# A change to a kernel

A Trainium2 kernel in raw Bass. Each change is traced through the code before it is run; then its result is given, and at the end why.

## The inputs

From the reference program:

~~~python
D_MODEL = 1024
BATCH = 1
SEQ = 256
DEPTH = 1
DEC_BATCH = 8
DEC_SEQ = 16
PAST_LEN = 256
CHUNK = 64
S5_WIDTH = 512
S5_GROUP = 16
S5_GROUPS = S5_WIDTH // S5_GROUP
S5_STATE = 64
RET_HEADS = 4
RET_DK = 128
RET_DV = 256
RET_QK = RET_HEADS * RET_DK
RET_V = RET_HEADS * RET_DV
ROPE_BASE = 10000.0
MOE_GROUPS = 4
MOE_EXPERTS = 8
MOE_TOPK = 2
MOE_FF = 256
EPS = 1e-6
IN_SPLITS = (S5_WIDTH, RET_QK, RET_QK, RET_V, RET_V, D_MODEL, D_MODEL)
IN_WIDTH = S5_WIDTH + 2 * RET_QK + 2 * RET_V + 2 * D_MODEL
kernel_name = 'hybrid_s5_retention_hmoe_stream_step'
~~~

The reference program's inputs, by name, type and shape:

~~~text
x_prompt: float32 [1, 256, 1024]
x_sample: float32 [8, 16, 1024]
state_s5_re: float32 [1, 8, 32, 64]
state_s5_im: float32 [1, 8, 32, 64]
state_ret: float32 [1, 8, 4, 128, 256]
c_prompt: float32 [1, 1024]
c_sample: float32 [8, 1024]
w_ada: float32 [1, 1024, 6144]
b_ada: float32 [1, 6144]
norm1: float32 [1, 1024]
norm2: float32 [1, 1024]
w_in: float32 [1, 1024, 5632]
s5_a_re: float32 [1, 32, 64]
s5_a_im: float32 [1, 32, 64]
s5_log_dt: float32 [1, 32]
s5_b_re: float32 [1, 32, 64, 16]
s5_b_im: float32 [1, 32, 64, 16]
s5_c_re: float32 [1, 32, 16, 64]
s5_c_im: float32 [1, 32, 16, 64]
s5_d: float32 [1, 512]
s5_w_glu: float32 [1, 512, 512]
s5_b_glu: float32 [1, 512]
w_s5_out: float32 [1, 512, 1024]
w_ret_out: float32 [1, 1024, 1024]
w_out: float32 [1, 1024, 1024]
w_rg: float32 [1, 1024, 4]
b_rg: float32 [1, 4]
w_re: float32 [1, 4, 1024, 8]
b_re: float32 [1, 4, 8]
w1: float32 [1, 4, 8, 1024, 256]
w3: float32 [1, 4, 8, 1024, 256]
w2: float32 [1, 4, 8, 256, 1024]
final_norm: float32 [1024]
~~~

## The kernel

This version passes the check below. Parts that the changes do not touch are left out, as marked.

~~~python
import numpy as np
import concourse.bass as bass
from concourse import mybir
from contextlib import ExitStack
D = 1024
SEQ = 256
STREAMS = 8
FRAMES = 16
T = 3
NTOK = T * 128
KD = D // 128
S5W = 512
NST = 16
HEADS = 4
DK = 128
DV = 256
GROUPS = 4
EXPERTS = 8
NEXP = GROUPS * EXPERTS
FF = 256
EPS = 1e-6
NCOND = 1 + STREAMS
CHUNK = 64
PAST = 256
CAP = 64
PAIRS = NEXP // 2
MAXPASS = NTOK // CAP
META = 3
NO_ROW = 4096
LC = 4
NCH = NTOK // LC
NPC = SEQ // LC
V_DT, V_ARE, V_AIM, V_N1, V_N2, V_D, V_BG, V_BR = 0, 16, 32, 48, 56, 64, 68, 72
V_N = 73
C_ID, C_UP, C_ONE, C_IOTA, C_PAR, C_PAIR, C_REV, C_PT, C_HALF = 0, 128, 256, 384, 512, 544, 576, 608, 613
C_N = 616
R_ROPE, R_XI, R_KD, R_ZM = 0, 768, 832, 840
R_N = 848
# ... lines 39 to 82 left out
def build(nc, A):
    f32, i32, f32r = mybir.dt.float32, mybir.dt.int32, mybir.dt.float32r
    ALU, ACT, AX = mybir.AluOpType, mybir.ActivationFunctionType, mybir.AxisListType
    MUL, ADD, SUB = ALU.mult, ALU.add, ALU.subtract
    ctx = ExitStack()
    with ctx:
        def sem(name):
            return ctx.enter_context(nc.semaphore(name))
        WORDS = 53200
        WEIGHTS = 24576
        base = (nc.sbuf_base + 31) // 32 * 32
        mem = [ctx.enter_context(nc.sbuf_tensor("weights", [128, WEIGHTS], f32)),
               ctx.enter_context(nc.sbuf_tensor("working", [128, WORDS - WEIGHTS], f32))]
        def shaped(v, *shape):
            if len(shape) == 1:
                return v
            names = " ".join(f"d{i}" for i in range(len(shape)))
            return v.rearrange(f"p ({names}) -> p {names}", **{f"d{i}": s for i, s in enumerate(shape)})
        def at(off, *shape, dt=None):
            n = int(np.prod(shape))
            assert off + n <= WEIGHTS or WEIGHTS <= off and off + n <= WORDS, (off, shape)
            v = mem[0][:, off:off + n] if off < WEIGHTS else mem[1][:, off - WEIGHTS:off - WEIGHTS + n]
            if dt is not None:
                v = v.bitcast(dt)
            return shaped(v, *shape)
        def part_at(off, *shape):
            n = int(np.prod(shape))
            if (off, n) not in part_tensors:
                part_tensors[off, n] = nc.alloc_sbuf_tensor_at(f"parts{off}", [128, n], f32r, offset=base + 4 * off)
            return shaped(part_tensors[off, n][:, :], *shape)
        part_tensors = {}
        class Region:
            def __init__(self, start, end):
                self.next, self.end = start, end
            def __call__(self, *shape, dt=None):
                o = self.next
                self.next += int(np.prod(shape))
                assert self.next <= self.end, (self.next, self.end)
                return at(o, *shape, dt=dt)
        PANEL, RING = 4096, 5
        UP, DOWN = KD * 2 * FF, 2 * D
# ... lines 124 to 128 left out
        DEAD = keep.next
# ... lines 130 to 143 left out
        x_in = at(B0 + 3072, T, D)
# ... lines 145 to 153 left out
        h0 = early(2, NST, STREAMS)
# ... lines 155 to 163 left out
        U = work(NST, NCH)
# ... lines 165 to 177 left out
        def bt(i, r):
            v = bt_most[:, i // 2] if i < 12 else bt_last[:, i // 2 - 6]
            return v[:, 128 * (2 * (i % 2) + r):128 * (2 * (i % 2) + r) + 128]
# ... lines 181 to 231 left out
        slot = route(2, T)
# ... lines 233 to 246 left out
        def row_loads(n):
            return n // 3 + 1
# ... lines 249 to 252 left out
        LATER = (MAXPASS - 1) * PAIRS
# ... lines 254 to 259 left out
        wup = at(0, 2, 2, UP)
        wup2 = at(WORDS - 5 * D - 2 * UP, 2, UP)
        ups = [wup[:, 0], wup[:, 1], wup2]
        fnorm = at(WORDS - 5 * D - 2 * UP, D)
        wdown = at(4 * UP, 2, 2, DOWN)
        downs = [[wdown[:, 0, 0], wdown[:, 0, 1]], [wdown[:, 1, 0], wdown[:, 1, 1]],
                 [at(DEAD, DOWN), at(B0 + 2048, DOWN)]]
        def up_loads(n):
            return n // 3 + 1 + (n % 3 == 2)
        def down_loads(n):
            return (n // 3 + 1) * (1 + (n % 3 == 2))
        ps = [ctx.enter_context(nc.psum_tensor(f"bank{i}", [128, 512], f32)) for i in range(8)]
        n2_d = nc.dram_tensor("n2_rows", (NTOK, D), f32).ap()
        y_d = nc.dram_tensor("expert_rows", (2 * NTOK, D), f32).ap()
        full = [sem(f"bank{i}_full") for i in range(8)]
        free = [sem(f"bank{i}_free") for i in range(8)]
        act_own, dve_own, pool_own = sem("act_own"), sem("dve_own"), sem("pool_own")
        panel_in = [sem(f"panel_in{i}") for i in range(RING + 1)]
        names = ("const_in cond_in vecs_in x_in starts_in bb_in ct_in h0_in adab_in adab_later_in tables_in mask_in0 mask_in1 "
                 "s0_in0 s0_in1 s0_in2 x2_in fn_in ys_in0 ys_in1 ys_in2 "
                 "silu_c x_ssq x_ms x_rstd xn_ready scales1 scales3 prompt_xT prompt_x2T disc_exp expin_ready ang_ready disc_sin rotation_ready zeroed "
                 "skips_ready bb_ready ct_ready bst_ready bd_ready pq_ready diag_ready u_copied ada_read decay_ready rot_ready scanned h_ready z_ready oT_ready rope_done "
                 "qx_ready kd_ready kz_ready o_ssq o_ms o_rstd og_ready merged x2_ready "
                 "np_found n2_ssq n2_ms n2_rstd xn2_ready e_in_ready e_out_ready sel_ready records_ready later_records cval_ready cval2_ready "
                 "np_ready w_split w_high n1_high n1_split ada_in0 ada_in1 glu_in oT_split ogT_split mT_split up_in0 up_in1 up_in2 up_late0 up_late1 up_late2 h_half down_in0 down_in1 down_in2 gathered0 gathered1 gathered2 scattered0 scattered1 rows_out tr_done "
                 "xgT_ready h_done silu_ready hs_ready hTp_done hT_ready y_done y_copied gate_copied gidx_copied sidx_copied x3_ready y_summed y3_ssq y3_ms "
                 "y3_rstd yout_ready hf_out kv_out s0_out0 s0_out1 s0_out2 n2_out  y_out").split()
        S = {n: sem(n) for n in names}
        tally = {}
        class Own:
            def __init__(self, eng, own):
                self.eng, self.own = eng, own
            def __call__(self, ins, ready=None, frees=None):
                if frees is not None:
                    b, n = turns[frees]
                    ins.then_inc(free[b], 1)
                    self.eng.wait_ge(free[b], n)
                    return
                s = S[ready] if ready else self.own
                key = ready or id(s)
                tally[key] = tally.get(key, 0) + 1
                ins.then_inc(s, 1)
                self.eng.wait_ge(s, tally[key])
# ... lines 303 to 305 left out
        def turn(name, bank=None):
            if bank is None:
                bank = (0, 1, 2, 3, 7)[rotating[0] % 5]
                rotating[0] += 1
            if uses[bank]:
                nc.tensor.wait_ge(free[bank], uses[bank])
            uses[bank] += 1
            turns[name] = (bank, uses[bank])
            return ps[bank]
        def filled(ins, name):
            ins.then_inc(full[turns[name][0]], 1)
        def multiplied(eng, name):
            b, n = turns[name]
            eng.wait_ge(full[b], n)
            return ps[b]
        def copied(eng, name):
            b, n = turns[name]
            eng.wait_ge(free[b], n)
# ... lines 324 to 333 left out
        def panel(key, kt, width):
            return at(place[panel_at[key]] * PANEL, kt, width)
        def panel_high(key, kt, width):
            return part_at(high_place[key] * PANEL, kt, width)
        def panel_low(key, kt, width):
            return part_at(place[panel_at[key]] * PANEL, kt, width)
        def panel_arrived(eng, key):
            i = panel_at[key]
            eng.wait_ge(panel_in[place[i]], 16 * arrival[i])
        def last_users(i, words=None):
            lo, hi = words or (place[i] * PANEL, (place[i] + 1) * PANEL)
            found = {}
            for j in range(i):
                for q in [place[j]] + ([high_place[panels[j]]] if panels[j] in high_place else []):
                    if q * PANEL < hi and (q + 1) * PANEL > lo:
                        found[q] = j
            return sorted(set(found.values()))
        def released(eng, key):
            if key[0] == "ada" and key[2] < 3:
                eng.wait_ge(S["ada_read"], key[2] + 1)
            elif key[0] == "ada":
                multiplied(eng, ("ada", 0))
            else:
                multiplied(eng, last_turn[key])
        def high_place_free(eng, key):
            q = high_place[key]
            for j in last_users(panel_at[key], (q * PANEL, (q + 1) * PANEL)):
                released(eng, panels[j])
        def ada1_place(k):
            return (k + 1) % 2
# ... lines 364 to 366 left out
        def _(pe):
            mm = nc.tensor.matmul
            def transposes(name, pieces, bank=None):
                o = turn(name, bank)
                for off, n, m, piece in pieces:
                    ins = nc.tensor.transpose(o[0:n, off:off + m], piece, ident[0:m, 0:m])
                filled(ins, name)
# ... lines 374 to 401 left out
            def adaT(m, bank=None):
                copied(pe, ("ada", m))
                transposes(("adaT", m), [(128 * c, 128, 128, modrow[:, m, 128 * c:128 * c + 128]) for c in range(4)], bank)
# ... lines 405 to 417 left out
            def chan_gemm(name, wv, c, rhs, kt):
                o = turn(name)
                for k in range(kt):
                    ins = mm(o[:, 0:NTOK], wv[:, k, 128 * c:128 * c + 128], rhs[:, k, :], start=k == 0, stop=k == kt - 1)
                filled(ins, name)
            def prompt_transposes(name, of, g, bank=None):
                transposes((name, "P", g), [(256 * n + 128 * t, 128, 128, of[:, t, 128 * (2 * g + n):128 * (2 * g + n) + 128])
                                            for n in range(2) for t in range(2)], bank)
            def stream_transposes(name, of, g, bank=None):
                transposes((name, "S", g), [(128 * n, 128, 128, of[:, 2, 128 * (4 * g + n):128 * (4 * g + n) + 128])
                                            for n in range(4)], bank)
            def modulated(name, k):
                if k % 2 == 0:
                    pe.wait_ge(S[f"prompt_{name}"], k // 2 + 1)
                else:
                    copied(pe, (name, "P", k // 2))
                if k % 4 == 0:
                    copied(pe, (name, "S", k // 4))
            pe.wait_ge(S["const_in"], 16)
            pe.wait_ge(S["silu_c"], 1)
            for j in range(3):
# ... lines 439 to 449 left out
            def chunk_inputs(a):
                copied(pe, ("u", a))
                copied(pe, ("BT", 2 * a))
                copied(pe, ("BT", 2 * a + 1))
                for r in range(2):
                    o = turn(("bu", a, r), 5 + r)
                    for q in range(4):
                        ins = mm(o[:, NCH * q:NCH * q + NCH], bt(4 * a + q, r), U[:, 4 * a + q, :], start=True, stop=True)
                    filled(ins, ("bu", a, r))
# ... lines 459 to 489 left out
            def u_chunks(c, banks):
                wv = panel(("in", 0), KD, 512)
                o = [turn(("u", c + n), bank) for n, bank in enumerate(banks)]
                for k in range(KD):
                    if c == 0:
                        modulated("xT", k)
                    for n in range(2):
                        ins = mm(o[n][:, 0:NTOK], wv[:, k, 128 * (c + n):128 * (c + n) + 128], nT[:, k, :],
                                 start=k == 0, stop=k == KD - 1)
                        if k == KD - 1:
                            filled(ins, ("u", c + n))
                last_turn["in", 0] = ("u", c + 1)
            def b_transposes(first, last):
                pe.wait_ge(S["bst_ready"], 4)
                for g in range(first, last):
                    transposes(("BT", g), [(128 * n, 128, 128, bst[:, n % 2, 2 * g + n // 2].rearrange("p m c -> p (m c)"))
                                           for n in range(4)], 1 + g % 3)
# ... lines 507 to 514 left out
            def by_head(r, n):
                for h in range(HEADS):
                    transposes((n, h), [(128 * t, 128, 128, qk[:, r, t, 128 * h:128 * h + 128]) for t in range(T)])
            def scores(h):
                copied(pe, ("qT", h))
                copied(pe, ("kT", h))
                o = turn(("s", h))
                mm(o[:, 0:256], kT[:, h, 0:128], qT[:, h, 0:256], start=True, stop=True)
                mm(o[:, 256:384], kT[:, h, 128:256], qT[:, h, 128:256], start=True, stop=True)
                filled(mm(o[:, 384:512], kT[:, h, 256:384], qT[:, h, 256:384], start=True, stop=True), ("s", h))
# ... lines 525 to 599 left out
            def gate_row(name, m, v, hf, bank=None):
                o = turn((name, v, hf), bank)
                j = hf if m == 1 else 2 + hf
                filled(mm(o[:, :], spread[:, j, v, :], modrow[:, m, :], start=True, stop=True), (name, v, hf))
            pe.wait_ge(S["x2_in"], 16 * (T + 1))
            for v in range(2):
                for hf in range(2):
# ... lines 607 to 624 left out
            def back_to_rows(t):
                for hf in range(2):
                    transposes(("n2", t, hf), [(128 * c, 128, 128, nT[:, 4 * hf + c, 128 * t:128 * t + 128]) for c in range(4)])
            pe.wait_ge(S["tables_in"], 48)
            o = turn("router")
            for k in range(KD):
# ... lines 631 to 649 left out
            def stay_busy(n):
                for _ in range(n):
                    mm(ps[4][:, :], ident, const[:, 0:512], start=True, stop=True)
# ... lines 653 to 661 left out
            def records(name, ready, values, n, bank=None):
                pe.wait_ge(S[ready], 1)
                o = turn(name, bank)
                for j in range(2 * T):
                    ins = mm(o[:, 0:META * n], soh[:, j, :], values[:, j].rearrange("p c w -> p (c w)"),
                             start=j == 0, stop=j == 2 * T - 1)
                filled(ins, name)
# ... lines 669 to 674 left out
            for b in range(7):
                if uses[b]:
                    pe.wait_ge(free[b], uses[b])
            def rows_by_channel(t, u, again=False):
                i = 2 * t + u
                if again:
# ... lines 681 to 685 left out
                if not (isinstance(i, int) and i == 0):
                    pe.wait_ge(S["xgT_ready"], 2 * i)
                for k in range(KD):
                    ins = nc.tensor.transpose(ps[k // 4][:, 128 * (k % 4):128 * (k % 4) + 128],
                                              rows[:, 128 * k:128 * k + 128], ident)
                ins.then_inc(S["tr_done"], 1)
            def up(t, u, first=False, slot=None):
                i = 2 * t + u
                again = slot is not None
                loads = t + up_loads(PAIRS - 1 - 2 * u) - PAIRS // 2 + 1 if again else up_loads(i)
                if not again:
                    slot = i % 3
                pe.wait_ge(S["xgT_ready"], 2 * i + 2)
                if not first:
                    pe.wait_ge(S["hs_ready"], i - 1)
                for k in range(KD):
                    if k == 0:
                        pe.wait_ge(S[f"up_in{slot}"], 16 * loads)
                    if k == KD // 2:
                        ins.then_inc(S["h_half"], 1)
                        pe.wait_ge(S[f"up_late{slot}"], 16 * loads)
                    for e in range(2):
                        ins = mm(ps[2 + u][64 * e:64 * e + 64, :], xgT[:, u, k, 64 * e:64 * e + 64],
                                 ups[slot][:, e, 512 * k:512 * k + 512], start=k == 0, stop=k == KD - 1)
                ins.then_inc(S["h_done"], 1)
            def hidden_by_channel(t, u):
                i = 2 * t + u
                pe.wait_ge(S["hs_ready"], i + 1)
                if not (isinstance(i, int) and i == 0):
                    pe.wait_ge(S["hT_ready"], i)
                for k in range(2):
                    ins = nc.tensor.transpose(ps[4][:, 128 * k:128 * k + 128], hs[:, u, 128 * k:128 * k + 128], ident)
                ins.then_inc(S["hTp_done"], 1)
            def down(t, u, slot=None):
                i = 2 * t + u
                if slot is None:
                    pe.wait_ge(S[f"down_in{i % 3}"], 16 * down_loads(i))
                    slot = i % 3
                else:
                    pe.wait_ge(S[f"down_in{u}"], 16 * (t + down_loads(PAIRS - 1 - 2 * u) - PAIRS // 2 + 1))
                pe.wait_ge(S["hT_ready"], i + 1)
                if not (isinstance(i, int) and i == 0):
                    pe.wait_ge(S["y_copied"], 2 * i)
                for hf in range(2):
                    for k in range(2):
                        for e in range(2):
                            o_ = 1024 * k + 512 * hf
                            ins = mm(ps[5 + hf][64 * e:64 * e + 64, :], hT[:, u, k, 64 * e:64 * e + 64],
                                     downs[slot][e][:, o_:o_ + 512], start=k == 0, stop=k == 1)
                ins.then_inc(S["y_done"], 1)
            LAST = PAIRS // 2 - 1
            rows_by_channel(0, 0)
            up(0, 0, True)
            for i in range(1, PAIRS):
                rows_by_channel(i // 2, i % 2)
                hidden_by_channel((i - 1) // 2, (i - 1) % 2)
                down((i - 1) // 2, (i - 1) % 2)
# ... lines 743 to 755 left out
        def _(sp):
            for t in range(T):
                sp.dma_start(x_in[:, t, :], A["x"][t, :, :]).then_inc(S["x_in"], 16)
            sp.dma_start(bbpad, A["bb"]).then_inc(S["bb_in"], 16)
            def half_panel(m, k):
                return A["p_ada"][4 * m + k // 2, :, 2048 * (k % 2):2048 * (k % 2) + 2048]
            def ada1_load(k):
                if k < 2:
                    multiplied(sp, ("y", 3))
                else:
                    sp.wait_ge(S["ada_read"], 3 + k - 1)
                n = ada1_place(k)
                sp.dma_start(at(ada1_at[n], 2048), half_panel(1, k)).then_inc(S[f"ada_in{n}"], 16)
            def glu_load():
                sp.wait_ge(S["ada_read"], 3 + KD - 1)
                sp.dma_start(at(ada1_at[1], 2048), A["p_glu"][0, :, :]).then_inc(S["glu_in"], 16)
            def ada2_load(k):
                if k < 2:
                    sp.wait_ge(S["og_ready"], T * HEADS)
                    for r, n in enumerate((3, 3, 2)):
                        sp.wait_ge(S[f"s0_out{r}"], 16 * n)
                    sp.wait_ge(S["kv_out"], 16 * HEADS)
                else:
                    sp.wait_ge(S["ada_read"], 3 + KD - 1 + k - 1)
                sp.dma_start(at(ada2_at[k % 2], 2048), half_panel(2, k)).then_inc(S[f"ada_in{k % 2}"], 16)
            for i, key in enumerate(panels):
                for j in last_users(i):
                    released(sp, panels[j])
                if key == ("in", 9):
                    sp.wait_ge(S["oT_ready"], 4)
                    sp.wait_ge(S["hf_out"], 16)
                if key == ("in", 2):
                    multiplied(sp, ("BT", 7))
                    sp.wait_ge(S["bd_ready"], 1)
                if key == ("in", 0):
                    sp.dma_start(ctpad, A["ct"]).then_inc(S["ct_in"], 16)
                d = src[key[0]][4 * key[1] + key[2] if key[0] == "ada" else key[1], :, :]
                sp.dma_start(at(place[i] * PANEL, PANEL), d).then_inc(panel_in[place[i]], 16)
                if key == ("in", 1):
                    sp.wait_ge(S["bst_ready"], 4)
                    sp.dma_start(starts, A["c_starts"]).then_inc(S["starts_in"], 16)
                    sp.dma_start(h0, A["h0"]).then_inc(S["h0_in"], 16)
                    sp.dma_start(wr, A["w_router"]).then_inc(S["tables_in"], 16)
                    sp.dma_start(rec, A["c_rec"]).then_inc(S["tables_in"], 16)
                    sp.dma_start(rc, A["c_ret"]).then_inc(S["tables_in"], 16)
                if key in (("in", 5), ("in", 6)):
                    for k in ((0, 1), (2, 3, 4, 5))[key[1] - 5]:
                        ada1_load(k)
                if key == ("in", 7):
                    ada1_load(6)
                    ada1_load(7)
                    glu_load()
                if key == ("in", 10):
                    ada2_load(0)
# ... lines 810 to 816 left out
            FIRST, SECOND = slice(0, UP // 2), slice(UP // 2, UP)
            def free_place(lo, hi):
                for j in last_users(len(panels), (lo, hi)):
                    released(sp, panels[j])
            for u in range(2):
                free_place(u * 2 * UP, (u + 1) * 2 * UP)
                sp.dma_start(wup[:, u, :, FIRST], A["p_up"][u, :, :, FIRST]).then_inc(S[f"up_in{u}"], 16)
                sp.dma_start(wup[:, u, :, SECOND], A["p_up"][u, :, :, SECOND]).then_inc(S[f"up_late{u}"], 16)
                if u == 0:
                    sp.wait_ge(S["hf_out"], 16)
                free_place(4 * UP + u * 2 * DOWN, 4 * UP + (u + 1) * 2 * DOWN)
                sp.dma_start(wdown[:, u], A["p_down"][u, :, :, :]).then_inc(S[f"down_in{u}"], 16)
            def up_load(n):
                sp.wait_ge(S["h_half"], n - 2)
                sp.dma_start(ups[n % 3][:, :, FIRST], A["p_up"][n, :, :, FIRST]).then_inc(S[f"up_in{n % 3}"], 16)
                sp.wait_ge(S["h_done"], n - 2)
                sp.dma_start(ups[n % 3][:, :, SECOND], A["p_up"][n, :, :, SECOND]).then_inc(S[f"up_late{n % 3}"], 16)
            def down_load(n):
                sp.wait_ge(S["y_done"], n - 2)
                if n % 3 == 2:
                    for e in range(2):
                        sp.dma_start(downs[2][e], A["p_down"][n, :, e, :]).then_inc(S["down_in2"], 16)
                else:
                    sp.dma_start(wdown[:, n % 3], A["p_down"][n, :, :, :]).then_inc(S[f"down_in{n % 3}"], 16)
            multiplied(sp, ("g2", 1, 1))
            sp.wait_ge(S["n2_ssq"], T)
            sp.wait_ge(S["n2_out"], 16 * T)
            sp.dma_start(wup2[:, 1, FIRST], A["p_up"][2, :, 1, FIRST]).then_inc(S["up_in2"], 16)
            sp.dma_start(wup2[:, 1, SECOND], A["p_up"][2, :, 1, SECOND]).then_inc(S["up_late2"], 16)
            for g in range(4):
                copied(sp, ("x2T", "P", g))
            for g in range(2):
                copied(sp, ("x2T", "S", g))
            sp.dma_start(downs[2][0], A["p_down"][2, :, 0, :]).then_inc(S["down_in2"], 16)
            sp.wait_ge(S["gathered0"], 16)
            sp.dma_start(wup2[:, 0, FIRST], A["p_up"][2, :, 0, FIRST]).then_inc(S["up_in2"], 16)
            sp.dma_start(wup2[:, 0, SECOND], A["p_up"][2, :, 0, SECOND]).then_inc(S["up_late2"], 16)
            sp.wait_ge(S["records_ready"], 1)
            sp.dma_start(downs[2][1], A["p_down"][2, :, 1, :]).then_inc(S["down_in2"], 16)
            for n in range(3, PAIRS):
                up_load(n)
                down_load(n)
            sp.wait_ge(S["h_done"], PAIRS - 1)
            sp.dma_start(fnorm, A["final_norm"].partition_broadcast(128)).then_inc(S["fn_in"], 16)
            def load_again(t, m, u):
                sp.wait_ge(S["h_done"], 2 * t)
                sp.dma_start(wup[:, u, :, FIRST], A["p_up"][2 * m + u, :, :, FIRST]).then_inc(S[f"up_in{u}"], 16)
                sp.dma_start(wup[:, u, :, SECOND], A["p_up"][2 * m + u, :, :, SECOND]).then_inc(S[f"up_late{u}"], 16)
                sp.wait_ge(S["y_done"], 2 * t)
                sp.dma_start(wdown[:, u], A["p_down"][2 * m + u, :, :, :]).then_inc(S[f"down_in{u}"], 16)
            sp.wait_ge(S["np_ready"], 1)
            passes = sp.value_load(npi[0:1, 0:1], min_val=1, max_val=MAXPASS)
            with sp.If(passes > 1):
                with sp.Fori(PAIRS // 2, passes * (PAIRS // 2)) as t:
                    load_again(t, t % (PAIRS // 2), 0)
                    load_again(t, t % (PAIRS // 2), 1)
# ... lines 873 to 876 left out
        def _(act):
            run = Own(act, act_own)
            A_ = nc.scalar.activation
            cp = nc.scalar.copy
            act.dma_start(vecs[:, 0:V_N], A["vecs"]).then_inc(S["vecs_in"], 16)
            act.dma_start(condraw, A["condT"]).then_inc(S["cond_in"], 16)
            act.dma_start(const, A["c_keep"]).then_inc(S["const_in"], 16)
            act.dma_start(adab, A["b_ada"][0, :, :]).then_inc(S["adab_in"], 16)
            act.wait_ge(S["vecs_in"], 16)
            run(A_(disc[:, 0, :], vecs[:, V_DT:V_DT + NST], ACT.Exp), "disc_exp")
            act.wait_ge(S["expin_ready"], 1)
# ... lines 888 to 891 left out
            run(A_(disc[:, 6, :], disc[:, 4, :], ACT.Sin, scale=0.5), "disc_sin")
            act.wait_ge(S["cond_in"], 16)
            run(A_(condT, condraw, ACT.Silu), "silu_c")
            def compact(dst, src, ready):
                for par in range(2):
                    half = slice(64 * par, 64 * par + 64)
                    run(cp(dst[half], src[half, :, :, 16 * par:16 * par + 16]), ready)
            act.wait_ge(S["bb_in"], 16)
            compact(bbraw, bbpad, "bb_ready")
            act.wait_ge(S["x_in"], 16 * T)
            for t in range(T):
                run(A_(sqj, x_in[:, t, :], ACT.Square, accum_out=stat[:, t:t + 1]), "x_ssq")
# ... lines 904 to 907 left out
            for t in range(T):
                run(A_(x_in[:, t, :], x_in[:, t, :], ACT.Copy, scale=stat[:, 48 + t:49 + t]), "xn_ready")
            act.wait_ge(S["ct_in"], 16)
            compact(ctraw, ctpad, "ct_ready")
            def mod_columns(m):
                o = multiplied(act, ("adaT", m)).rearrange("p (c j s) -> p c j s", c=4, j=4)
                pieces = [(h, v, j) for h, v in {0: [(0, 0), (1, 1)], 1: [(1, 2)], 2: [(0, 3)]}[m] for j in range(2)]
                for n, (half, vec, j) in enumerate(pieces):
                    run(cp(scsh[:, vec, 4 * j:4 * j + 4, :], o[:, :, 2 * half + j, 0:NCOND]),
                        frees=("adaT", m) if n == len(pieces) - 1 else None)
            def modulate(name, sc, sh):
                act.wait_ge(S[f"scales{sc}"], 1)
                for k in range(KD):
                    o = multiplied(act, (name, "P", k // 2))
                    ins = A_(nT[:, k, 0:SEQ], o[:, 256 * (k % 2):256 * (k % 2) + 256], ACT.Identity,
                             scale=scsh[:, sc, k, 0:1], bias=scsh[:, sh, k, 0:1])
                    if k % 2 == 0:
                        run(ins, f"prompt_{name}")
                    else:
                        run(ins, frees=(name, "P", k // 2))
            mod_columns(0)
            modulate("xT", 1, 0)
            def leading_parts(key):
                panel_arrived(act, key)
                high_place_free(act, key)
                run(cp(panel_high(key, PANEL, 1), panel(key, PANEL, 1)), "w_high")
            for g in range(2):
                copied(act, ("xT", "S", g))
            def u_out(c):
                o = multiplied(act, ("u", c))
                for q in range(4):
                    for m in range(LC):
                        run(cp(U[32 * m:32 * m + 32, 4 * c + q, :], o[32 * q:32 * q + 32, m:NTOK:LC]), "u_copied")
                run(cp(stat[:, 60:61], o[:, 0:1]), frees=("u", c))
            def decays(a):
                if a == 0:
                    act.wait_ge(S["starts_in"], 16)
                else:
                    act.wait_ge(S["scanned"], 2 * a)
                for q in range(4):
                    run(A_(decay[:, q, :], starts, ACT.Copy, scale=disc[:, 1, 4 * a + q:4 * a + q + 1]), "decay_ready")
            def toep_out(a):
                o = multiplied(act, ("T", a))
                run(cp(toep[:, 4 * a:4 * a + 4, :].rearrange("p q c -> p (q c)"), o[:, :]), frees=("T", a))
            def z_out(a):
                o = multiplied(act, ("y", a))
                run(A_(zT[:, a, :], o[:, 0:NTOK], ACT.Gelu_apprx_tanh), "z_ready")
                run(cp(stat[:, 60:61], o[:, 0:1]), frees=("y", a))
            def b_out(first, last):
                for g in range(first, last):
                    o = multiplied(act, ("BT", g))
                    run(cp(bt_most[:, g] if g < 6 else bt_last[:, g - 6], o[:, :]), frees=("BT", g))
# ... lines 960 to 999 left out
            def gate_out(p, t):
                o = multiplied(act, ("in", p, t))
                run(A_(gates[:, p - 7, t, :], o[:, :], ACT.Sigmoid), frees=("in", p, t))
            def o_squares(h):
                for t in range(T):
                    o = multiplied(act, ("oA", h) if t < 2 else ("oB", h))
                    run(A_(oj, o[:, DV * (t % 2):DV * (t % 2) + DV], ACT.Square,
                           accum_out=stat[:, 8 + T * h + t:9 + T * h + t]), "o_ssq")
# ... lines 1008 to 1032 left out
            def gate2_out(v, hf):
                o = multiplied(act, ("g2", v, hf))
                act.wait_ge(S["x2_ready"], T * (hf + 1))
                run(cp(gte[:, v, 512 * hf:512 * hf + 512], o[:, :]), frees=("g2", v, hf))
# ... lines 1037 to 1056 left out
            def rows_copy(t, u, first=False):
                i = 2 * t + u
                act.wait_ge(S["tr_done"], i + 1)
                if not first:
                    act.wait_ge(S["h_done"], i - 1)
                for c in range(2):
                    cp(at(B0 + u * 1024 + 512 * c, 512), ps[c][:, :]).then_inc(S["xgT_ready"], 1)
            def silu(t, u, first=False):
                i = 2 * t + u
                act.wait_ge(S["h_done"], i + 1)
                if not first:
                    act.wait_ge(S["hTp_done"], i - 1)
                A_(hs[:, u, :], ps[2 + u][:, 0:FF], ACT.Silu).then_inc(S["silu_ready"], 1)
                if not first:
                    act.wait_ge(S["y_copied"], 2 * i - 2)
                cp(gatecol[:, u, :], metaf[:, bass.ds(i, 1), 2]).then_inc(S["gate_copied"], 1)
            def rows_out(t, u, first=False):
                i = 2 * t + u
                act.wait_ge(S["y_done"], i + 1)
                act.wait_ge(S["gate_copied"], i + 1)
                if not first:
                    act.wait_ge(S[f"scattered{u}"], 16 * t)
                for hf in range(2):
                    A_(yb[:, u, 512 * hf:512 * hf + 512], ps[5 + hf][:, :], ACT.Copy, scale=gatecol[:, u, :])\
                        .then_inc(S["y_copied"], 1)
            LAST = PAIRS // 2 - 1
            rows_copy(0, 0, True)
# ... lines 1084 to 1109 left out
            for t in range(T):
                act.wait_ge(S["x3_ready"], t + 1)
                run(A_(sq3, x2[:, t, :], ACT.Square, accum_out=stat[:, 40 + t:41 + t]), "y3_ssq")
            for t in range(T):
# ... lines 1114 to 1118 left out
        def _(dve):
# ... lines 1120 to 1122 left out
            def bc(v, axis, n):
                v = v.unsqueeze(axis)
                shape = list(v.shape)
                shape[axis] = n
                return v.broadcast_to(shape)
            def x_mean_squares():
                dve.wait_ge(S["x_ssq"], T)
                run(ts(stat[:, 4:7], stat[:, 0:3], 1.0 / D, EPS, MUL, ADD), "x_ms")
# ... lines 1131 to 1135 left out
            MAGIC = 12582912.0
# ... lines 1137 to 1144 left out
            PI = 3.1415925
# ... lines 1146 to 1164 left out
            def product(out, a, b, re=True):
                t1, t2 = (stat_tmp[:, n] for n in range(2))
                n = out.shape[-1]
                x, y = (0, 1) if re else (1, 0)
                run(tt(t1[:, :, 0:n], a[0], b[x], MUL))
                run(tt(t2[:, :, 0:n], a[1], b[y], MUL))
                run(tt(out, t1[:, :, 0:n], t2[:, :, 0:n], SUB if re else ADD))
# ... lines 1172 to 1194 left out
            def mod_rows(m):
                o = multiplied(dve, ("ada", m))
                if m == 0:
                    dve.wait_ge(S["adab_in"], 16)
                else:
                    dve.wait_ge(S["adab_later_in"], 16 * m)
                run(tt(modrow[:, m, :], o[:, :], adab, ADD), frees=("ada", m))
            def scales(vec, norm, m):
                copied(dve, ("adaT", m))
                run(stt(scsh[:, vec], scsh[:, vec], 1.0, bc(vecs[:, norm:norm + KD], 2, NCOND), ADD, MUL), f"scales{vec}")
            def modulate(name, sc, sh):
                for g in range(2):
                    ks = slice(4 * g, 4 * g + 4)
                    o = multiplied(dve, (name, "S", g)).rearrange("p (k b f) -> p k b f", k=4, f=FRAMES)
                    smp = nT[:, ks, SEQ:NTOK].rearrange("p k (b f) -> p k b f", f=FRAMES)
                    run(tt(smp, o, bc(scsh[:, sc, ks, 1:NCOND], 3, FRAMES), MUL))
                    run(tt(smp, smp, bc(scsh[:, sh, ks, 1:NCOND], 3, FRAMES), ADD), frees=(name, "S", g))
            def b_by_lag(r, op):
                for par in range(2):
                    half = slice(64 * par, 64 * par + 64)
                    run(tt(bst[half, r, :, :, 16 * par:16 * par + 16], bprod[half, 2 * r], bprod[half, 2 * r + 1], op), "bst_ready")
# ... lines 1216 to 1222 left out
            dve.wait_ge(S["ct_ready"], 2)
            dve.wait_ge(S["zeroed"], 2)
            for r in range(2):
                run(tt(ctmp[:, 0], by_lag(ctraw[:, 0], 5), by_chan(al[:, r]), MUL))
                run(tt(ctmp[:, 1], by_lag(ctraw[:, 1], 5), by_chan(al[:, 1 - r]), MUL))
                for par in range(2):
                    half = slice(64 * par, 64 * par + 64)
                    dst = pq[half, r, :, :, 16 * par:16 * par + 16]
                    if r == 0:
                        run(tt(dst, ctmp[half, 0], ctmp[half, 1], SUB), "pq_ready")
                    else:
                        run(stt(dst, ctmp[half, 0], -1.0, ctmp[half, 1], MUL, SUB), "pq_ready")
            dve.wait_ge(S["h0_in"], 16)
            for r in range(2):
                run(tt(h0s[:, r], h0[:, r], bc(d_(1), 2, STREAMS), MUL))
            def split(v, high, low, ready):
                run(nc.vector.tensor_copy(high, v))
                run(tt(low, v, high, SUB), ready)
            def split_panel(n):
                key = split_keys[6 + n]
                panel_arrived(dve, key)
                high_place_free(dve, key)
                split(panel(key, PANEL, 1), panel_high(key, PANEL, 1), panel_low(key, PANEL, 1), "w_split")
            def lesser_parts(n, lo=0, hi=PANEL):
                key = split_keys[n]
                dve.wait_ge(S["w_high"], n + 1)
                part = slice(lo, hi)
                run(tt(panel_low(key, PANEL, 1)[:, part], panel(key, PANEL, 1)[:, part], panel_high(key, PANEL, 1)[:, part], SUB),
                    "w_split" if hi == PANEL else None)
# ... lines 1252 to 1293 left out
            lesser_parts(4)
            dve.wait_ge(S["tables_in"], 48)
            rope = rc[:, R_ROPE:R_ROPE + 768].rearrange("p (t s d) -> p t s d", t=T, s=4)
            tmp = [rtm[:, n] for n in range(4)]
# ... lines 1298 to 1401 left out
            split_panel(8)
            dve.wait_ge(S["x2_in"], 16 * (T + 1))
            for v in range(2):
                for hf in range(2):
# ... lines 1406 to 1421 left out
            def first_largest(x, n, onehot, largest):
                w = tw[:, :, 0:n]
                run(tred(largest, x, AX.X, ALU.max))
                run(tt(w, x, bc(largest, 2, n), ALU.is_equal))
                run(tt(w, w, bc(const[:, C_REV:C_REV + n], 1, T), MUL))
                run(tred(nth, w, AX.X, ALU.max))
                run(tt(onehot, w, bc(nth, 2, n), ALU.is_equal))
# ... lines 1429 to 1450 left out
            run(tt(wk[:, 1, :], wk[:, 0, :], e_out[:, 12:15], MUL))
            dve.wait_ge(S["tables_in"], 48)
            run(nc.vector.tensor_copy(rec[:, :, :, 2], wk))
            o = multiplied(dve, "rank")
# ... lines 1455 to 1464 left out
            def picks(first, n, onehot, values, ready):
                run(tt(onehot, bc(kt6(column), 2, n), bc(const[:, C_IOTA + first:C_IOTA + first + n], 1, 2 * T), ALU.is_equal))
                run(tt(values, bc(onehot, 3, META), bc(rec6, 2, n), MUL), ready)
# ... lines 1468 to 1470 left out
            def read_records(name, first, n, ready):
                o = multiplied(dve, name)[:, 0:META * n].rearrange("p (c w) -> p c w", w=META)
                run(nc.vector.tensor_copy(metaf[:, first:first + n, 2], o[:, :, 2]))
                run(ts(metai[:, first:first + n, 0:2], o[:, :, 0:2], float(NO_ROW), None, ADD), ready)
# ... lines 1475 to 1484 left out
            def pair(t, u, first=False):
                i = 2 * t + u
                dve.wait_ge(S["silu_ready"], i + 1)
                tt(hs[:, u, :], hs[:, u, :], ps[2 + u][:, FF:2 * FF], MUL).then_inc(S["hs_ready"], 1)
                dve.wait_ge(S["hTp_done"], i + 1)
                if not first:
                    dve.wait_ge(S["y_done"], i - 1)
                nc.vector.tensor_copy(hT[:, u].rearrange("p k s -> p (k s)"), ps[4][:, 0:FF]).then_inc(S["hT_ready"], 1)
            pair(0, 0, True)
            pair(0, 1, True)
            with dve.Fori(1, PAIRS // 2) as t:
                pair(t, 0)
                pair(t, 1)
            with dve.If(passes > 1):
                with dve.Fori(PAIRS // 2, passes * (PAIRS // 2)) as t:
                    pair(t, 0)
                    pair(t, 1)
            for v in range(2):
                for hf in range(2):
                    copied(dve, ("g2", v, hf))
            dve.wait_ge(S["fn_in"], 16)
            def mean_square(t):
                dve.wait_ge(S["y3_ssq"], t + 1)
                run(ts(stat[:, 44 + t:45 + t], stat[:, 40 + t:41 + t], 1.0 / D, EPS, MUL, ADD), "y3_ms")
            for t in range(T):
                dve.wait_ge(S[f"ys_in{t}"], 16)
                y = ys[:, t, 0, :]
                if t == T - 1:
                    dve.wait_ge(S["y_summed"], 1)
                else:
                    run(tt(y, y, ys[:, t, 1, :], ADD))
                run(tt(y, y, gte[:, t // 2, :], MUL))
                if t:
# ... lines 1518 to 1525 left out
        def _(pool):
            run = Own(pool, pool_own)
            tt = nc.gpsimd.tensor_tensor
            def bc(v, axis, n):
                v = v.unsqueeze(axis)
                shape = list(v.shape)
                shape[axis] = n
                return v.broadcast_to(shape)
            run(nc.gpsimd.memset(bst, 0.0), "zeroed")
            run(nc.gpsimd.memset(pq, 0.0), "zeroed")
            half = const[:, C_HALF:C_HALF + 3]
            pool.wait_ge(S["const_in"], 16)
            pool.wait_ge(S["rotation_ready"], 1)
            cpy = nc.gpsimd.tensor_copy
# ... lines 1540 to 1549 left out
            def doubled(n):
                cr, ci = re[:, :, n - 1:n].broadcast_to([128, NST, n]), im[:, :, n - 1:n].broadcast_to([128, NST, n])
                ar, ai = re[:, :, 0:n], im[:, :, 0:n]
                ta, tb = rtmp[:, 0, :, 0:n], rtmp[:, 1, :, 0:n]
                run(tt(ta, ar, cr, MUL))
                run(tt(tb, ai, ci, MUL))
                run(tt(re[:, :, n:2 * n], ta, tb, SUB))
                run(tt(ta, ar, ci, MUL))
                run(tt(tb, ai, cr, MUL))
                run(tt(im[:, :, n:2 * n], ta, tb, ADD))
# ... lines 1560 to 1574 left out
            copied(pool, ("ada", 0))
            pool.dma_start(adab, A["b_ada"][1, :, :]).then_inc(S["adab_later_in"], 16)
            copied(pool, ("y", 3))
            pool.wait_ge(S["h_ready"], 4)
            for h in range(2):
                pool.dma_start(msk[:, h, :], A["c_mask"][h, :, :]).then_inc(S[f"mask_in{h}"], 16)
            def states_in(n):
                pool.dma_start(s0[n % 3], A["s0"][n // 2, :, 4 * (n % 2):4 * (n % 2) + 4, :]).then_inc(S[f"s0_in{n % 3}"], 16)
# ... lines 1583 to 1585 left out
            states_in(2)
            pool.wait_ge(S["adab_later_in"], 16)
            copied(pool, ("ada", 1))
            pool.dma_start(adab, A["b_ada"][2, :, :]).then_inc(S["adab_later_in"], 16)
            for h in range(HEADS):
                copied(pool, ("kvp", h))
# ... lines 1592 to 1611 left out
            for t in range(T):
                pool.dma_start(x2[:, t, :], A["x"][t, :, :]).then_inc(S["x2_in"], 16)
            pool.dma_start(spread, A["c_spread"]).then_inc(S["x2_in"], 16)
            for t in range(T):
                pool.wait_ge(S["n2_ms"], t + 1)
# ... lines 1617 to 1622 left out
            pool.wait_ge(S["n2_out"], 16 * T)
            def gather_rows(to, index, ready):
                pool.nop(nofuse=True)
                nc.gpsimd.indirect_dma_start(out=to, out_offset=None, in_=n2_d, in_offset=ind(ap=index, axis=0),
                                             bounds_check=NTOK - 1, oob_is_err=False).then_inc(S[ready], 16)
            def scatter_rows(of, index, ready):
                pool.nop(nofuse=True)
                nc.gpsimd.indirect_dma_start(out=y_d, out_offset=ind(ap=index, axis=0), in_=of, in_offset=None,
                                             bounds_check=2 * NTOK - 1, oob_is_err=False).then_inc(S[ready], 16)
            def gather(i):
                if i == 2:
                    pool.wait_ge(S["later_records"], 1)
                if i >= 3:
                    pool.wait_ge(S["tr_done"], i - 2)
                gather_rows(rows_in[i % 3], metai[:, i, 0:1], f"gathered{i % 3}")
            def scatter(i):
                pool.wait_ge(S["y_copied"], 2 * i + 2)
                scatter_rows(yb[:, i % 2, :], metai[:, i, 1:2], f"scattered{i % 2}")
            def gather_again(t, u):
                i = 2 * t + u
                pool.wait_ge(S["tr_done"], 2 * t)
                nc.gpsimd.tensor_copy(gidx[:, u, :], metai[:, bass.ds(i, 1), 0]).then_inc(S["gidx_copied"], 1)
                pool.wait_ge(S["gidx_copied"], i + 1 - PAIRS)
                gather_rows(rows_in[u], gidx[:, u, 0:1], f"gathered{u}")
            def scatter_again(t, u):
                i = 2 * t + u
                pool.wait_ge(S[f"scattered{u}"], 16 * t)
                nc.gpsimd.tensor_copy(sidx[:, u, :], metai[:, bass.ds(i, 1), 1]).then_inc(S["sidx_copied"], 1)
                pool.wait_ge(S["sidx_copied"], i + 1 - PAIRS)
                pool.wait_ge(S["y_copied"], 2 * i + 2)
                scatter_rows(yb[:, u, :], sidx[:, u, 0:1], f"scattered{u}")
            for i in range(3):
# ... lines 1655 to 1676 left out
            for t in range(T):
                pool.wait_ge(S["y3_ms"], t + 1)
                run(tt(stat[:, 57 + t:58 + t], stat[:, 44 + t:45 + t], half[:, 0:1], ALU.pow), "y3_rstd")
def kernel(**inputs):
# ... lines 1681 to 1683 left out
    C = np.ascontiguousarray
    l = 0
    G, P, J = 32, 64, 16
    def rows(w, kt, n):
        return w.reshape(kt, 128, n).transpose(1, 0, 2).reshape(128, kt * n)
    def panels(w, kt, width):
        n = w.shape[1] // width
        return C(w.reshape(kt, 128, n, width).transpose(2, 1, 0, 3).reshape(n, 128, kt * width))
# ... lines 1692 to 1727 left out
    h0 = np.stack([g[n][l].reshape(STREAMS, NST, 128).transpose(2, 1, 0) for n in ("state_s5_re", "state_s5_im")], 1)
# ... lines 1729 to 1740 left out
    A = {}
    for name, a in arrays.items():
        A[name] = nc.dram_tensor(f"in_{name}", a.shape, mybir.dt.from_np(a.dtype), kind="ExternalInput").ap()
    outs = {"o_y": (T, 128, D), "o_s5": (128, 2 * NST * NCOND), "o_retp": (HEADS, DK, DV), "o_rets": (HEADS, DK, STREAMS, DV)}
    for name, shape in outs.items():
        A[name] = nc.dram_tensor(f"out_{name}", shape, mybir.dt.float32, kind="ExternalOutput").ap()
# ... lines 1747 to 1755 left out
~~~

## The check

Each version is built for the chip and then run in the instruction-level simulator with its race detector on. The run must end, and the outputs must be finite and agree with the reference within bounds. A version can fail by a data race, a semaphore race, a deadlock, NaN or inf, wrong values, a read of memory that it has not written, or a refusal by the build. The simulator fills memory that was never written with NaN and refuses most reads of bytes that still belong to an earlier tile. The race detector takes semaphore waits and drains, with what follows from them, as order. Queue order serves between TensorE's matmuls and transposes, except in the row-tile case below; on another engine it does not order a compute instruction's write after an earlier compute instruction's read, whatever the distance. It also counts as data races, when nothing orders them, two engines on one PSUM bank and 32-partition quadrant, reads included; two matmuls from different row tiles of one tiling mode into one bank and quadrant; and two Pool instructions in which different Q7 cores both read or both write the same 16 partitions, the cores being counted from each operand's start partition. A wait on an engine's compute instruction covers its earlier compute instructions. Most reads of SBUF or PSUM bytes last written under another tensor's name are refused, padding included.

## Change 1, to the kernel above

~~~diff
--- before.py
+++ after.py
@@ -703,7 +703,9 @@
                         pe.wait_ge(S[f"up_in{slot}"], 16 * loads)
                     if k == KD // 2:
                         ins.then_inc(S["h_half"], 1)
-                        pe.wait_ge(S[f"up_late{slot}"], 16 * loads)
+                        pe.wait_ge(S[f"up_late{slot}"], 16 * (loads + (again and u)))
+                    if k == 3 * KD // 4 and not again and i == PAIRS - 1:
+                        pe.wait_ge(S["up_late1"], 16 * (up_loads(PAIRS - 3) + 1))
                     for e in range(2):
                         ins = mm(ps[2 + u][64 * e:64 * e + 64, :], xgT[:, u, k, 64 * e:64 * e + 64],
                                  ups[slot][:, e, 512 * k:512 * k + 512], start=k == 0, stop=k == KD - 1)
@@ -722,11 +724,13 @@
                     pe.wait_ge(S[f"down_in{i % 3}"], 16 * down_loads(i))
                     slot = i % 3
                 else:
-                    pe.wait_ge(S[f"down_in{u}"], 16 * (t + down_loads(PAIRS - 1 - 2 * u) - PAIRS // 2 + 1))
+                    pe.wait_ge(S[f"down_in{u}"], 16 * (t + u + down_loads(PAIRS - 1 - 2 * u) - PAIRS // 2 + 1))
                 pe.wait_ge(S["hT_ready"], i + 1)
                 if not (isinstance(i, int) and i == 0):
                     pe.wait_ge(S["y_copied"], 2 * i)
                 for hf in range(2):
+                    if isinstance(i, int) and i == PAIRS - 1 and hf:
+                        pe.wait_ge(S["down_in1"], 16 * (down_loads(PAIRS - 3) + 1))
                     for k in range(2):
                         for e in range(2):
                             o_ = 1024 * k + 512 * hf
@@ -853,9 +857,20 @@
             sp.dma_start(wup2[:, 0, SECOND], A["p_up"][2, :, 0, SECOND]).then_inc(S["up_late2"], 16)
             sp.wait_ge(S["records_ready"], 1)
             sp.dma_start(downs[2][1], A["p_down"][2, :, 1, :]).then_inc(S["down_in2"], 16)
-            for n in range(3, PAIRS):
+            for n in range(3, PAIRS - 1):
                 up_load(n)
                 down_load(n)
+            LASTUP, THIRD, LATEST = wup[:, 0], slice(UP // 2, 3 * UP // 4), slice(3 * UP // 4, UP)
+            sp.wait_ge(S["h_half"], PAIRS - 3)
+            sp.dma_start(LASTUP[:, :, FIRST], A["p_up"][PAIRS - 1, :, :, FIRST]).then_inc(S["up_in0"], 16)
+            sp.wait_ge(S["h_done"], PAIRS - 3)
+            sp.dma_start(LASTUP[:, :, THIRD], A["p_up"][PAIRS - 1, :, :, THIRD]).then_inc(S["up_late0"], 16)
+            sp.dma_start(LASTUP[:, :, LATEST], A["p_up"][PAIRS - 1, :, :, LATEST]).then_inc(S["up_late1"], 16)
+            sp.wait_ge(S["y_done"], PAIRS - 3)
+            for hf in range(2):
+                to = wdown[:, 0].rearrange("p e (k h d) -> p (e k) h d", k=2, h=2)[:, :, hf, :]
+                of = A["p_down"][PAIRS - 1, :, :, :].rearrange("p e (k h d) -> p (e k) h d", k=2, h=2)[:, :, hf, :]
+                sp.dma_start(to, of).then_inc(S[f"down_in{hf}"], 16)
             sp.wait_ge(S["h_done"], PAIRS - 1)
             sp.dma_start(fnorm, A["final_norm"].partition_broadcast(128)).then_inc(S["fn_in"], 16)
             def load_again(t, m, u):
~~~

### Trace

1. The hunks, in order.
 - `up`, k == 4: the `up_late{slot}` threshold grows by `16 * (again and u)`. Touches `up_late0..2`.
 - `up`, k == 6: new PE wait on `up_late1` for pair 15.
 - `down`, repeat branch: the `down_in{u}` threshold grows by 16·u.
 - `down`, pair 15, hf == 1: new PE wait on `down_in1`.
 - SP: the loop stops at n = 14. Pair 15 is loaded in pieces: FIRST on `up_in0`, THIRD on `up_late0`, LATEST on `up_late1`, and `wdown[:, 0]` in two halves on `down_in0` and `down_in1`. Waits: `h_half`, `h_done`, `y_done`, each >= 13.

2. Constants: PAIRS = 16, KD = 8, UP = 8·2·256 = 4096, DOWN = 2048. Slots go by n % 3, so pair 15 uses slot 0, pair 13 slot 1, pair 14 slot 2. FIRST is 0:2048 (k 0 to 3), THIRD 2048:3072 (k 4, 5), LATEST 3072:4096 (k 6, 7). `512 * k` at k = 6 is 3072, and `3 * KD // 4` is 6. The pieces cover the slot and the new wait sits exactly before the first read of LATEST.

3. Final counts on `up_late`. `up_loads(15)` = 6: slot 0 is loaded for 0, 3, 6, 9, 12, 15, so `up_late0` reaches 96 with THIRD. `up_late1` gets pairs 1, 4, 7, 10, 13, that is 80, and LATEST makes 96. The new wait is `16 * (up_loads(PAIRS - 3) + 1)` = 16·(5 + 1) = 96. The total agrees. For pair 1 the wait is 16, for pair 7 it is 48, for pair 13 it is 16·5 = 80; `again and u` is False there and adds 0.

4. Repeat passes, t = 8: for u = 0, loads = 8 + 6 - 8 + 1 = 7, so `up_late0` must reach 112, and it holds 96 plus one load. For u = 1, loads = 8 + 5 - 8 + 1 = 6, `up_in1` needs 96 (80 + 16), and `up_late1` needs 16·7 = 112 (96 + 16). At t = 15 each has grown by 7 more loads on both sides. The counts close.

5. Counts on `down_in`: `down_loads(15)` = 6, so the first wait of `down(15)` is `down_in0` >= 96: five earlier loads and the hf = 0 half. The hf = 1 wait is 16·(5 + 1) = 96 on `down_in1`. Repeat, t = 8: u = 0 gives 8 + 0 + 6 - 8 + 1 = 7 and u = 1 gives 8 + 1 + 5 - 8 + 1 = 7, both 112, matching. No wait asks for more than arrives, so no deadlock comes from the arithmetic.

6. Are the half-loads of `wdown[:, 0]` well formed? A partition holds e (step 2048), k (step 1024), h (step 512), d. `(e k)` merges into four blocks of step 1024, and choosing h gives [128, 4, 512]. The PE reads `o_ = 1024 * k + 512 * hf`, 512 wide. The hf = 0 half is precisely what the first pass reads. Both sides keep partition as dim 0, and the last dim is contiguous. Legal and complete.

7. Is slot 0 free when written? FIRST waits `h_half` >= 13, that is `up(12)` past k = 3; THIRD and LATEST wait `h_done` >= 13, `up(12)` complete; the halves wait `y_done` >= 13, `down(12)` complete. Pair 12 was the last user of slot 0. The data overwrite is safe.

8. Does each wait on the shared semaphores still identify its own load? Before the change, `up_late1` was raised only by slot 1 loads, and load n waited `h_done` >= n - 2, which means `up(n - 3)` had already consumed the previous load's count. LATEST breaks that pairing: it is a slot 0 load that raises a slot 1 semaphore.
 - SP issues pair 13's SECOND with `.then_inc(S[f"up_late{n % 3}"], 16)` after `h_done` >= 11.
 - SP issues LATEST after `sp.wait_ge(S["h_done"], PAIRS - 3)`, 13, meaning pairs 0 to 12 are done.
 - The PE's consumer of pair 13's SECOND is `up(13)`, waiting `up_late1` >= 80. Its own `h_done` increment is the fourteenth.
 So LATEST may be issued before `up(13)` has passed its wait for 80. From 64, both pair 13's SECOND and LATEST can raise the semaphore toward 80.

9. Might something between order them? SP's waits after issuing pair 13's SECOND are `y_done` >= 11, then pair 14's `h_half`, `h_done` and `y_done` >= 12, then `h_half` >= 13 and `h_done` >= 13. The `h_half` increment precedes the late wait within `up`, and 13 increments end at `up(12)` anyway. `up(12)` waits only on slot 0's semaphores. None of these implies that pair 13's SECOND has landed. Both transfers leave from SP, but issue order is not completion: the Trainium skill's DMA page says completion is not FIFO per issuing engine and that two DMAs in flight sharing a semaphore can satisfy an intermediate wait with the later one's engine counts. The wait for 80 is such an intermediate wait. The suspicion holds.

10. The same test on `down_in1`. Pair 13's down load raises it from 64 to 80 after `y_done` >= 11. The hf = 1 half of pair 15 raises it after `y_done` >= 13, that is after `down(12)`. `down(13)` waits `down_in1` >= 80 and adds the fourteenth `y_done`. The hf = 1 half can be in flight before that wait is passed, so a second wait has the same ambiguity.

11. `up_late0`, `up_in0` and `down_in0`: previous load is pair 12, consumed by `up(12)` or `down(12)` before the new issue. These close. Repeat loads wait `h_done` >= 16 and `y_done` >= 16, past both of pair 15's new waits, so they add no ambiguity. Part of `rows_by_channel` and the PE tail are left out; neither lies on SP's queue between the loads at fault.

12. Weighing: totals, slices and buffer releases are right, so wrong thresholds or a deadlock are not expected. The fault is structural: `up_late1` >= 80 in `up(13)` can be met by increments of pair 13's SECOND or of LATEST, with `down_in1` >= 80 repeating it. A data race on slot 1's late half is its consequence; the ambiguous wait itself comes first. The forecast is a semaphore race on `up_late1`.

Verdict before the run: it fails with a semaphore race (chance of passing: 9 in 100).

### Result

The version failed with a semaphore race.

~~~text
SemaphoreRace: PE (I-3051) waits for semaphore $213 up_late1 >= 80, which can be met by SP (I-3490) (incremented it to 80) and also by SP (I-3504) (incremented it to 96): on hardware the wait may pass after either.
~~~

## Trying a fix

Step 8 found it: $213 `up_late1` >= 80 is pair 13's wait on PE (I-3051), I-3490 its SECOND, I-3504 LATEST; step 10 repeats it on `down_in1`. Both pieces need counts nobody else still awaits: the spent `bb_in` and `ct_in`, with the repeat thresholds restored.

~~~diff
--- before.py
+++ after.py
@@ -704,7 +704,7 @@
                     if k == KD // 2:
                         ins.then_inc(S["h_half"], 1)
-                        pe.wait_ge(S[f"up_late{slot}"], 16 * (loads + (again and u)))
+                        pe.wait_ge(S[f"up_late{slot}"], 16 * loads)
                     if k == 3 * KD // 4 and not again and i == PAIRS - 1:
-                        pe.wait_ge(S["up_late1"], 16 * (up_loads(PAIRS - 3) + 1))
+                        pe.wait_ge(S["bb_in"], 32)
                     for e in range(2):
                         ins = mm(ps[2 + u][64 * e:64 * e + 64, :], xgT[:, u, k, 64 * e:64 * e + 64],
@@ -725,5 +725,5 @@
                     slot = i % 3
                 else:
-                    pe.wait_ge(S[f"down_in{u}"], 16 * (t + u + down_loads(PAIRS - 1 - 2 * u) - PAIRS // 2 + 1))
+                    pe.wait_ge(S[f"down_in{u}"], 16 * (t + down_loads(PAIRS - 1 - 2 * u) - PAIRS // 2 + 1))
                 pe.wait_ge(S["hT_ready"], i + 1)
                 if not (isinstance(i, int) and i == 0):
@@ -731,5 +731,5 @@
                 for hf in range(2):
                     if isinstance(i, int) and i == PAIRS - 1 and hf:
-                        pe.wait_ge(S["down_in1"], 16 * (down_loads(PAIRS - 3) + 1))
+                        pe.wait_ge(S["ct_in"], 32)
                     for k in range(2):
                         for e in range(2):
@@ -866,10 +866,10 @@
             sp.wait_ge(S["h_done"], PAIRS - 3)
             sp.dma_start(LASTUP[:, :, THIRD], A["p_up"][PAIRS - 1, :, :, THIRD]).then_inc(S["up_late0"], 16)
-            sp.dma_start(LASTUP[:, :, LATEST], A["p_up"][PAIRS - 1, :, :, LATEST]).then_inc(S["up_late1"], 16)
+            sp.dma_start(LASTUP[:, :, LATEST], A["p_up"][PAIRS - 1, :, :, LATEST]).then_inc(S["bb_in"], 16)
             sp.wait_ge(S["y_done"], PAIRS - 3)
             for hf in range(2):
                 to = wdown[:, 0].rearrange("p e (k h d) -> p (e k) h d", k=2, h=2)[:, :, hf, :]
                 of = A["p_down"][PAIRS - 1, :, :, :].rearrange("p e (k h d) -> p (e k) h d", k=2, h=2)[:, :, hf, :]
-                sp.dma_start(to, of).then_inc(S[f"down_in{hf}"], 16)
+                sp.dma_start(to, of).then_inc(S[("down_in0", "ct_in")[hf]], 16)
             sp.wait_ge(S["h_done"], PAIRS - 1)
             sp.dma_start(fnorm, A["final_norm"].partition_broadcast(128)).then_inc(S["fn_in"], 16)
~~~

ACT waits for `bb_in` and `ct_in` >= 16 long before `h_done` reaches 13, so the second increments come after those waits; PE's waits for 32 need both loads. The first repeat of u = 1 needs 96 on `up_late1` and on `down_in1`, which is 80 plus one load. No semaphore or space is added. The remaining risk is a left-out use of the two borrowed semaphores or of `down` for pair 15. Chance of passing: 88 in 100.

The patched version passed the check.

The run confirms that the patched version as a whole passes; it was not run on a chip. The patch cures the fault: `LATEST` and the `hf == 1` half keep their early issue, and each raises a count whose only unfinished wait is the PE's wait for that piece. The `down_in1` hunks were not tested alone. What is given up is clarity: `bb_in` and `ct_in` now each serve two unrelated loads. The printed lines show no further place to mend.

## Why change 1 failed

An increment that a wait does not count is safe when it is ordered after that wait or after the increments that the wait counted; `LATEST` was ordered after neither. The DMA page of the Trainium skill agrees, since engines post their increments separately. In the passing kernel slot 1's next load waited for the consumer three pairs back, so its own load was the only one outstanding. On a chip the result could be wrong: the page reports stale reads from this sharing. That the chip does so here is not run.

The trace in hindsight. The forecast was right. Step 8 decided it, with step 9 showing that no SP wait covers pair 13's load. One false step: step 9 says "`up(12)` waits only on slot 0's semaphores". It also waits for `xgT_ready` at 26 and `hs_ready` at 11; neither shows that pair 13's SECOND has landed, so the finding stands. Step 10's second fault on `down_in1` has the same structure but was not reported; the patched version removes it by moving the `hf == 1` half to `ct_in`. Step 12's data race as a consequence was not reported either.

To carry over. When a change makes a DMA raise a semaphore on which another wait counts other loads, check that the new increment is ordered after that wait or after the increments that it counts; matching totals do not show it.
